# A change to a kernel

A Trainium2 kernel in Tile. Each change is traced through the code before it is run; then its result is given, and at the end why.

## The inputs

From the reference program:

~~~python
D_MODEL = 2048
BATCH = 1
SEQ = 256
DEPTH = 1
GRID_W = 64
GM_GROUPS = 8
GM_HEAD = 128
GM_WIDTH = GM_GROUPS * GM_HEAD
CHUNK = 128
NA_HEADS = 16
NA_HEAD_DIM = 64
NA_WIDTH = NA_HEADS * NA_HEAD_DIM
NA_KR = 8
NA_KC = 16
N_BRANCH = 2
IN_COLS = 2 * GM_WIDTH + 3 * NA_WIDTH + N_BRANCH * D_MODEL
D_FF = 5504
CONV_W = 3
RMS_EPS = 1e-6
LN_EPS = 1e-5
NEG_INF = -1e30
kernel_name = "hybrid_gmlp_natten_convffn_encoder"
_drawn_inputs = setup_inputs
def setup_inputs(seed: int = 0) -> dict:
    key = jax.random.key(seed)
    ks = jax.random.split(key, 17)
    f32 = jnp.float32
    n = lambda k, s: jax.random.normal(k, s, f32)
    return {
        "x": n(ks[0], (BATCH, SEQ, D_MODEL)),
        "norm_mix": 1.0 + 0.1 * n(ks[1], (DEPTH, D_MODEL)),
        "w_in": n(ks[2], (DEPTH, D_MODEL, IN_COLS)) * D_MODEL ** -0.5,
        "gm_ln_g": 1.0 + 0.1 * n(ks[3], (DEPTH, GM_WIDTH)),
        "gm_ln_b": 0.01 * n(ks[4], (DEPTH, GM_WIDTH)),
        "gm_w_s": n(ks[5], (DEPTH, GM_GROUPS, CHUNK, CHUNK)) * CHUNK ** -0.5,
        "gm_b_s": 1.0 + 0.1 * n(ks[6], (DEPTH, GM_GROUPS, CHUNK)),
        "na_rpb": 0.5 * n(ks[7], (DEPTH, NA_HEADS, 2 * NA_KR - 1, 2 * NA_KC - 1)),
        "w_branch": n(ks[8], (DEPTH, GM_WIDTH + NA_WIDTH, D_MODEL)) * GM_WIDTH ** -0.5,
        "w_out": n(ks[9], (DEPTH, D_MODEL, D_MODEL)) * D_MODEL ** -0.5,
        "norm_ffn": 1.0 + 0.1 * n(ks[10], (DEPTH, D_MODEL)),
        "w_up": n(ks[11], (DEPTH, D_MODEL, 2 * D_FF)) * D_MODEL ** -0.5,
        "conv_k": n(ks[12], (DEPTH, CONV_W, 2 * D_FF)) * CONV_W ** -0.5,
        "conv_b": 0.01 * n(ks[13], (DEPTH, 2 * D_FF)),
        "w_down": n(ks[14], (DEPTH, D_FF, D_MODEL)) * D_FF ** -0.5,
        "norm_final": 1.0 + 0.1 * n(ks[15], (D_MODEL,)),
    }
def setup_inputs(seed=0):
    import zlib
    import numpy as np
    out = dict(_drawn_inputs(seed))
    spreads = {}
    factors = {'gm_ln_b': 8.0, 'conv_b': 8.0}
    for name, (base, spread) in spreads.items():
        noise = np.random.default_rng([zlib.crc32(name.encode()), seed]).standard_normal(out[name].shape)
        drawn = base * np.exp(spread * noise) if base else spread * noise
        out[name] = __import__('jax').numpy.asarray(drawn.astype(out[name].dtype))
    for name, factor in factors.items():
        out[name] = (out[name] * factor).astype(out[name].dtype)
    return out
~~~

## The kernel

This version passes the check below. Parts that the changes do not touch are left out, as marked.

~~~python
from contextlib import ExitStack
import concourse.bass as bass
import concourse.tile as tile
from concourse import mybir
from concourse._compat import with_exitstack
from concourse.masks import make_identity
F32 = mybir.dt.float32
BF16 = mybir.dt.bfloat16
F32R = mybir.dt.float32r
AF = mybir.ActivationFunctionType
OP = mybir.AluOpType
AX = mybir.AxisListType
PSUM = bass.MemoryType.PSUM
T = 256
D = 2048
NT = T // 128
KD = D // 128
GMW = 1024
GMG = 8
HEADS = 16
NAW = 1024
DFF = 5504
NF = DFF // 128
IN_COLS = 2 * GMW + 3 * NAW + 2 * D
U0, V0, Q0, K0, VA0, GA0, GB0 = 0, 1024, 2048, 3072, 4096, 5120, 7168
RPB_R, RPB_C = 15, 31
NEG = -1e30
ROWS = T // 64
NBLK = 4
WIN = 32
WIN0 = (0, 8, 24, 32)
UNION = 40
HPG = 4
RUN = (ROWS - 1) * RPB_C + WIN
RMS_EPS = 1e-6
LN_EPS = 1e-5
LOAD_AHEAD = 5
SPLIT_AHEAD = 3
WAKE = 9
V_QUADS, V_ORDER = ((5,), (0, 1, 6, 7, 8, 9, 10, 11, 12, 13, 2, 3, 4, 5, 14, 15))
VA_QUADS, VA_ORDER = ((2, 4, 6), (6, 7, 0, 1, 2, 3, 10, 11, 4, 5, 14, 15, 12, 13, 8, 9))
X_TURN = ((0, 0), (3, 1), (4, 2), (5, 3), (1, 4), (2, 5), (6, 6), (7, 9))
SPLIT_TO = (2, 4, 4, 7, 8, 8, 11, 12, 12)
STATS_AT, NORM_AT, LN_AT, LATE_AT, ATTN_AT = ((7, 8, 10, 11, 13, 14, 15, 16), 17, 31, 33, 2)
LOAD_ROWS, LOAD_WS, LOAD_LN, LOAD_LATE = ((8, 11, 14, 17), 30, (24, 26, 28), 20)
GELU_AT = (21, 18)
X_SUMS = ((1, 5, 6), (2, 12, 13), (6, 18, 19))
# ... lines 48 to 59 stand in the diff
OUT_QUADS = ((1, 2, 3, 4, 5),) * 2
OUT_ORDER = ((10, 11, 0, 1, 6, 7, 2, 3, 8, 9, 4, 5, 12, 13, 14, 15),) * 2
OUT_SET = 3
OUT_JOB = (10, (15, 15, 15, 15), (17, 20))
OUT_SPLIT = ({3: (16, 14), 4: (5, 5)}, {3: (12, 10), 4: (12, 10)})
TURN_X2 = (13, 1)
Y_GAP = 224
PAD = 16
DOWN_PAIRS = (3, 5, 6, 7, 9, 10, 11, 13, 14, 15, 17, 18, 19)
DOWN_QUADS = (DOWN_PAIRS, (2, 4, 5, 6, 8, 9, 10, 12, 13, 14, 16, 17, 18))
DOWN_SPLIT = (6, 10, 14, 18)
DOWN_JOBS = ((1, 3), (5, 7), (9, 11), (13, 17))
FIN_AT = 36
@with_exitstack
def trunk_kernel(ctx, tc, x, x_t, vecs, w_in, ln_g, ln_b, w_st, b_s, rpb, w_branch, w_out, w_up, w_down,
                 norm_final, out):
    nc = tc.nc
    ctx.enter_context(tc.manual_schedule())
    def pool(name, side="left", bufs=1, space=None):
        kw = {} if space is None else {"space": space}
        st = ExitStack()
        p = st.enter_context(tc.tile_pool(name=name, bufs=bufs, side=side, reuse_waits="tile", **kw))
        return p, st
    def keep(name, side="left", bufs=1, space=None):
        p, st = pool(name, side, bufs, space)
        ctx.push(st)
        return p
    psum = keep("psum", bufs=8, space=PSUM)
    const = keep("const")
    wpool = keep("weights")
    tmp = keep("tmp")
    hpool = keep("hT")
    turns, turns_st = pool("turns")
    turns = {"p": turns}
    ypool, y_st = pool("yT", "right")
    junk = tmp.tile([128, 512], F32, name="junk")
    def bank():
        return psum.tile([128, 512], F32, name="bank")
    pieces = []
    def plan(src, row0, nk, blocks):
        first = len(pieces)
        for k in range(0, nk, 2):
            pieces.append((src, row0 + k * 128, min(2, nk - k), blocks, 128 * src.shape[-1]))
        return first
    def plan_wide(src, row0, order, c0):
        first = len(pieces)
        for k in order:
            pieces.append((src, row0 + k * 128, 2, (c0, 512, 1, 0), 512))
        return first
    raw, split_t = {}, {}
    whole, units, halved = {}, {}, set()
    n_loaded = [0]
    n_split = [0]
    def load_to(n):
        while n_loaded[0] < min(n, len(pieces)):
            i = n_loaded[0]
            n_loaded[0] += 1
            if i in preload:
                for f in preload[i]:
                    f()
            src, r0, kn, (c0, cn, nb, cs), step = pieces[i]
            if i in halved:
                kn = 1
            w = wpool.tile([128, 2, 512], F32, name="wraw", bufs=LOAD_AHEAD)
            ld = src.shape[-1]
            if i == 0:
                for k in range(kn):
                    nc.sync.dma_start(w[:, k, :cn], src[r0:r0 + 128, c0 + k * step:c0 + k * step + cn])
            elif nb == 1:
                nc.sync.dma_start(
                    w[:, :kn, :cn],
                    bass.AP(tensor=src.tensor, offset=src.offset + r0 * ld + c0,
                            ap=[[ld, 128], [step, kn], [1, cn]]))
            else:
                for b in range(nb):
                    nc.sync.dma_start(
                        w[:, :kn, b * cn:(b + 1) * cn],
                        bass.AP(tensor=src.tensor, offset=src.offset + r0 * ld + c0 + b * cs,
                                ap=[[ld, 128], [step, kn], [1, cn]]))
            raw[i] = w
            if i in whole:
                whole[i] = w
    def split_to(n):
        while n_split[0] < min(n, len(pieces)):
# ... lines 144 to 150 left out
            def part(k):
                nc.scalar.activation(h[:, k, :m], w[:, k, :m], AF.Copy)
                nc.vector.tensor_sub(l[:, k, :m], w[:, k, :m], h[:, k, :m].bitcast(F32))
            if i in units:
                part(slice(0, units[i]))
            elif i == 1:
                part(slice(0, 1))
                part(slice(1, 2))
            elif i:
                part(slice(0, kn))
            else:
                part(slice(0, 1))
                x_split(1)
                part(slice(1, 2))
# ... lines 165 to 167 left out
    def at(i, f):
        tasks.setdefault(i, []).append(f)
# ... lines 170 to 188 left out
    def spread_products(g, ps, i, h, l):
        kind, n0, nk, m, acts, done = g
        k0 = 2 * (i - n0)
        def high(k):
            for b, p in enumerate(ps):
                nc.tensor.matmul(p, h[:, k - k0, b * 128:(b + 1) * 128], acts(k), start=k == 0, stop=k == nk - 1)
        def low(k):
            for b, p in enumerate(ps):
# ... lines 197 to 208 left out
    def products(g, ps, i, b, h, l):
        kind, n0, nk, m, acts, done = g
        k0 = 2 * (i - n0)
        for kk in range(min(2, nk - k0)):
            k = k0 + kk
            a = acts(k)
            st, sp = k == 0, k == nk - 1
# ... lines 216 to 218 left out
            nc.tensor.matmul(p, xh, h[:, kk, :m], start=st, stop=False)
# ... lines 220 to 222 left out
    def run_group(g, by_block=0):
# ... lines 224 to 226 left out
        ps = None
        for i in range(n0, n1 - by_block):
            begin(i)
            h, l = split_t.pop(i)
            if ps is None:
                ps = [bank() for _ in range(nblk)]
# ... lines 233 to 246 left out
    def wide(src, row0, order, c0, acts, quads, room, done, sums=None, stored=None, split=None, late=False, lead=4, behind=()):
        n0 = plan_wide(src, row0, order, c0)
        boxes = {}
        for q in quads:
# ... lines 251 to 266 left out
            halves = late and q == quads[0]
            at(i - 3, lambda i=i, b=b, halves=halves: weight_sums(i, b, room, halves))
            if halves:
                at(i - 2, lambda b=b: b.pop("rest")())
            at(i - (1 if q in behind else 2), lambda b=b: weight_sums_split(b, room))
        return ("wide", n0, order, acts, quads, boxes, done)
    def sum_acts_at(i, j, box, pair, room, name, early=False):
        at(i, lambda: act_sums(pair(), box, room, early))
        at(j, lambda: act_sums_split(box, room, name))
    def triple(p, x, h, l, st, sp, **kw):
        xh, xl = x
        nc.tensor.matmul(p, xh, h, start=st, stop=False, **kw)
        nc.tensor.matmul(p, xl, h, start=False, stop=False, **kw)
        nc.tensor.matmul(p, xh, l, start=False, stop=sp, **kw)
    def act_blocks(w, a11, a21, a12, a22):
        s3, n1, p2, s4 = (w[:, n * 128:(n + 1) * 128] for n in range(4))
        nc.vector.tensor_sub(s3, a11, a21)
        nc.vector.tensor_sub(n1, a22, a21)
        nc.vector.tensor_add(p2, n1, a11)
        nc.vector.tensor_sub(s4, a12, p2)
    def act_sums(a, box, room, early):
        w = room("f", F32)
        f = w[:, 0].rearrange("p (k t) -> p k t", k=2)
        if early:
            for kk in range(2):
                nc.scalar.activation(f[:, kk], xr[:, 2 * a + kk], AF.Copy, scale=gmix[:, 2 * a + kk:2 * a + kk + 1])
        else:
            nc.vector.tensor_add(f, a[:, :, 0, :].bitcast(F32), a[:, :, 1, :].bitcast(F32))
        act_blocks(w[:, 1], *(f[:, k, t * 128:(t + 1) * 128] for k in range(2) for t in range(2)))
        box["w"] = w
    def turned_sums(q, box):
        f, w = mg["f", q], out_sums_room("f", F32)
        act_blocks(w[:, 1], *(f[:, n * 128:(n + 1) * 128] for n in range(4)))
        box["w"] = w
    def act_sums_split(box, room, name):
        w = box.pop("w")
        o = room(name, F32R)
        nc.scalar.activation(o[:, 0], w[:, 1], AF.Copy)
        nc.vector.tensor_sub(o[:, 1], w[:, 1], o[:, 0].bitcast(F32))
        box["s"], box["tile"] = sums_of(o), o
    def sums_of(o):
        return [(o[:, 0, n * 128:(n + 1) * 128], o[:, 1, n * 128:(n + 1) * 128]) for n in range(4)]
    def weight_sums(i, box, room, halves=False):
        r0, r1 = whole.pop(i), whole.pop(i + 1)
        t13, t24 = room("t13", F32), room("t24", F32)
        box["w"] = (t13, t24)
        def rest():
            nc.vector.tensor_add(t24[:, 1], t13[:, 0], r1[:, 1])
            nc.vector.tensor_add(t24[:, 0], r1[:, 0], t24[:, 1])
        nc.vector.tensor_add(t13[:, 0], r0[:, 0], r0[:, 1])
        nc.vector.tensor_add(t13[:, 1], r0[:, 1], r1[:, 1])
        if halves:
            box["rest"] = rest
        else:
            rest()
    def weight_sums_split(box, room):
        u = []
        for name, t in zip(("13", "24"), box.pop("w")):
            h, l = room("h" + name, F32R), room("l" + name, F32R)
            nc.scalar.activation(h, t, AF.Copy)
            nc.vector.tensor_sub(l, t, h.bitcast(F32))
            u.append((h, l))
        split_sums(box, u)
    def split_sums(box, u):
        box["t"] = {1: [x[:, 0] for x in u[0]], 3: [x[:, 1] for x in u[0]],
                    2: [x[:, 1] for x in u[1]], 4: [x[:, 0] for x in u[1]]}
    def run_wide(g, tail=0):
        kind, n0, order, acts, quads, boxes, done = g
        n1 = n0 + len(order)
        P = C = None
        begun = set()
        def first(t, c):
            new = (t, c) not in begun
            begun.add((t, c))
            return new
        def x_of(k, t):
            a = acts(k)
            return a[:, 0, t * 128:(t + 1) * 128], a[:, 1, t * 128:(t + 1) * 128]
        def plain(i, t, c):
            h, l = split_t[i]
            added = tail and (t, c) == (NT - 1, 1)
            kw = {"skip_group_check": True} if added else {}
            triple(C[t][c], x_of(order[i - n0], t), h[:, c], l[:, c], first(t, c), i == n1 - 1, **kw)
# ... lines 350 to 356 stand in the diff
                for t, c in ((0, 0), (0, 1), (1, 0), (1, 1)) if i > 1 else ((0, 0), (1, 0), (0, 1), (1, 1)):
                    plain(i, t, c)
                split_t.pop(i)
                continue
# ... lines 361 to 367 stand in the diff
                triple(C[0][0], x_of(k1, 0), h1[:, 0], l1[:, 0], first(0, 0), False)
                triple(C[0][1], boxes[q]["acts"]["s"][3], h1[:, 1], l1[:, 1], first(0, 1), False)
                split_t.pop(i)
                split_t.pop(i + 1)
                continue
            S, W = boxes[q]["acts"]["s"], boxes[q]["t"]
            triple(P[1], S[1], *W[1], st, sp)
            triple(P[3], S[0], *W[3], st, sp)
            triple(P[2], S[2], *W[2], st, sp)
            triple(C[1][0], x_of(k1, 1), *W[4], first(1, 0), False)
            if sp:
                done[0](P, i)
        if not tail:
            done[1](C, n1)
            return
        for t in range(NT):
            for c in range(2):
                for i in range(n1 - tail, n1):
                    if t == 0 and c == 0:
                        begin(i)
                    plain(i, t, c)
                done[1](C, t, c)
    def finish_tasks():
        i = cur[0] + 1
        while any(tasks.values()):
            run_tasks(i)
            i += 1
    idle = hpool.tile([128, 2 * 2 * T * 2], BF16, name="h7")
    nc.vector.memset(idle[:, :512], 1.0)
    ident = const.tile([128, 128], F32)
    make_identity(nc, ident)
    xin, xin_st = pool("xin")
    xs = xin.tile([128, NT, D], F32)
    xall = xin.tile([128, KD + KD * T], F32, name="xr")
    gmix, xr = xall[:, :KD], xall[:, KD:].rearrange("p (k t) -> p k t", t=T)
    def load_x(c0, n):
        nc.sync.dma_start(xs[:, :, c0:c0 + n],
                          bass.AP(tensor=x.tensor, offset=x.offset + c0, ap=[[D, 128], [128 * D, NT], [1, n]]))
    def load_xt(k, n, queue=None):
        c = slice(KD + k * T if k else 0, KD + (k + n) * T)
        (queue or nc.sync).dma_start(xall[:, c], x_t[:, c])
    const.tile([128, PAD], F32, name="pad")
    gffn = const.tile([128, KD], F32)
    ck = const.tile([128, 4, 2 * NF], F32)
    load_xt(0, 1, nc.scalar)
    load_xt(1, 1, nc.scalar)
    def load_late():
        nc.sync.dma_start(gffn, vecs[:, :KD])
        nc.sync.dma_start(ck.rearrange("p a b -> p (a b)"), vecs[:, KD:])
    def load_ws():
        nc.sync.dma_start(gm_pool["wsT"], w_st)
    one = const.tile([128, 1], F32)
    nc.vector.memset(one, 1.0)
    def sqrt_ready():
        nc.scalar.activation(one, one, AF.Sqrt)
    sqrt_ready()
    wake = bank()
    def keep_awake(n):
        for _ in range(n):
            nc.tensor.matmul(wake, idle[:, :128], idle[:, :512], start=True, stop=True)
    keep_awake(WAKE)
    def root(name, ssum, n, eps):
        a, r, s = (const.tile([128, ssum.shape[-1]], F32, name=f"{name}_{c}") for c in "ars")
        nc.vector.tensor_scalar(a, ssum, 1.0 / n, float(eps), op0=OP.mult, op1=OP.add)
        nc.scalar.activation(s, a, AF.Sqrt)
        return a, r, s
    def rstd(name, ssum, n, eps):
        return inverse(*root(name, ssum, n, eps))
    def inverse(a, r, s):
        nc.vector.reciprocal(r, s)
        nc.vector.tensor_mul(s, r, r)
        nc.vector.tensor_mul(s, s, a)
        nc.vector.tensor_scalar(s, s, -0.5, 1.5, op0=OP.mult, op1=OP.add)
        nc.vector.tensor_mul(r, r, s)
        return r
    def bcast_cols(r):
        rb = const.tile([128, T], F32, name="rb")
        p = bank()
        for t in range(NT):
            nc.tensor.matmul(p[:, t * 128:(t + 1) * 128], r[:, t:t + 1].to_broadcast([128, 128]), ident,
                             start=True, stop=True)
        nc.scalar.activation(rb, p[:, :T], AF.Copy)
        return rb
    def split_pair(p, dsts, gs):
        for kk in range(2):
            nc.scalar.activation(dsts[kk][:, 0, :], p[:, kk * T:(kk + 1) * T], AF.Copy,
                                 scale=1.0 if gs is None else gs[:, kk:kk + 1])
        for kk in range(2):
            hi, lo, v = dsts[kk][:, 0, :].bitcast(F32), dsts[kk][:, 1, :], p[:, kk * T:(kk + 1) * T]
            if gs is None:
# ... lines 458 to 460 left out
    def split_plain(p, dst):
        nc.scalar.activation(dst[:, 0, :], p, AF.Copy)
# ... lines 463 to 471 left out
    def x_split(k):
        a, g = xT[k], gmix[:, k:k + 1]
        if k:
            nc.scalar.activation(a[:, 0, :], xr[:, k], AF.Copy, scale=g)
# ... lines 476 to 485 left out
    def open_y():
        late = [n for *_, w, o in GATE_SUMS for n in (w, o)]
# ... lines 488 to 494 left out
        at(Y_LATE, rest)
# ... lines 496 to 498 left out
    def post_sums(P, x, spare):
        p1, p5, p6, p7 = P
        (x11, x12), (x21, x22) = x
        nc.scalar.activation(x11, p1, AF.Copy)
# ... lines 503 to 510 left out
    def ev_v_sums(P, i):
        def go():
            v = gm_pool["v"] = [gm_pool["p"].tile([128, GMW], F32, name=f"vg{t}") for t in range(NT)]
            gm_pool["v4"] = [[v[t][:, c * 512:(c + 1) * 512] for c in range(2)] for t in range(NT)]
            post_sums(P, gm_pool["v4"], junk)
        at(i + 1, go)
    def ev_v(ps, i):
        add_sums(ps, gm_pool["v4"])
        su = gm_pool["sum"] = const.tile([128, NT], F32, name="vsum")
# ... lines 520 to 525 left out
    def ln_stats():
        i = cur[0]
        nm = const.tile([128, NT], F32, name="nmu")
        s2 = const.tile([128, NT], F32, name="vs2")
        s4 = const.tile([128, NT, 2], F32, name="vs4")
        nr = const.tile([128, NT], F32, name="nmr")
# ... lines 532 to 570 left out
    def combine(ps):
        outs = []
        bs = []
        for p in ps:
            t = turns["p"].tile([128, T], F32, name="tb", bufs=3)
            nc.scalar.activation(t, p[:, T:], AF.Copy)
# ... lines 577 to 582 left out
    def mix(g):
        end_mix()
        p = bank()
# ... lines 586 to 596 left out
    def ev_va_sums(P, i):
        def go():
            va = at_pool["va"] = [first_room(n, F32) for n in ("t13", "t24")]
            at_pool["va4"] = [[v[:, c] for c in range(2)] for v in va]
            post_sums(P, at_pool["va4"], junk)
        at(i + 1, go)
    def ev_va(ps, i):
        add_sums(ps, at_pool["va4"])
        va = at_pool["va"]
        def scale():
            for t in range(NT):
                nc.scalar.activation(va[t], va[t], AF.Copy, scale=st1["r"][:, t:t + 1])
# ... lines 609 to 621 left out
    def ev_qk(j):
        def done(ps, i):
            a = combine(ps)
            rows_of = (slice(0, 64), slice(64, 128))
            def spread(b):
# ... lines 627 to 632 left out
                for s in range(2):
# ... lines 634 to 636 left out
                    nc.scalar.activation(packed(qs[own]), in_blocks(q[own]), AF.Copy)
                    nc.scalar.activation(ks[own], k[own], AF.Copy)
                    nc.scalar.activation(ks[oth], k[own], AF.Copy)
# ... lines 640 to 648 left out
    def bias_start(i, g):
        A = at_pool["p"]
        runs = []
        def load(b, r):
            t, half = divmod(b, 2)
            if b % 2 == 0 and r == 0:
                runs.append(A.tile([128, HPG, 128], F32, name=f"run{t}"))
            nc.gpsimd.dma_start(
                runs[t][half * 64 + r:half * 64 + 64:ROWS, :, :RUN],
# ... lines 658 to 660 left out
        def keep_window(b):
            t, half = divmod(b, 2)
            own = slice(half * 64, (half + 1) * 64)
# ... lines 664 to 669 left out
            def select(dst, src, n, side):
                sign, base, k0, k1 = side
                nc.gpsimd.affine_select(out=dst[:, :, k0:k1], in_=src[:, :, k0:k1] if src is dst else src,
# ... lines 673 to 690 left out
    def attend(hp, i):
        A = at_pool["p"]
        box = {}
        def scores():
            Q, K, KL = at_pool.pop(("qk", hp))
            pp = [bank() for _ in range(2)]
            for s in range(2):
                for t in range(NT):
                    o = pp[s][:, t * ROWS * UNION:(t + 1) * ROWS * UNION].rearrange("p (r c) -> p r c", r=ROWS)
                    c, k0 = slice(t * 128, (t + 1) * 128), WIN0[2 * t]
                    for n, k in enumerate((K[s], KL[s])):
# ... lines 702 to 705 left out
            for s in range(2):
                for half in range(2):
                    own = slice(half * 64, (half + 1) * 64)
                    v = pp[s][own, :NT * ROWS * UNION].rearrange("p (t r c) -> p t r c", t=NT, c=UNION)
                    nc.vector.scalar_tensor_tensor(
                        sc[own, s].rearrange("p t (r c) -> p t r c", c=WIN), v[:, :, :, half * 8:half * 8 + WIN], 0.125,
                        bias[own, :, (2 * hp + s) % HPG].rearrange("p t (r c) -> p t r c", c=WIN),
                        op0=OP.mult, op1=OP.add)
            mx = const.tile([128, 2, NT], F32, name="mx", bufs=2)
            sm = const.tile([128, 2, NT], F32, name="sm", bufs=2)
            nc.vector.tensor_reduce(mx, sc, axis=AX.X, op=OP.max, negate=True)
            box.update(p=sc, mx=mx, sm=sm)
            if hp % 2 and hp < HEADS // 2 - 1:
                bias_start(cur[0] + 1, hp // 2 + 1)
        def soft():
            sc, mx, sm = box["p"], box["mx"], box["sm"]
            for s in range(2):
                for t in range(NT):
                    nc.scalar.activation(sc[:, s, t, :], sc[:, s, t, :], AF.Exp, bias=mx[:, s, t:t + 1],
                                         accum_out=sm[:, s, t:t + 1])
            nc.vector.reciprocal(sm, sm)
        def weigh():
            sc, sm = box["p"], box["sm"]
            for s in range(2):
                for t in range(NT):
                    nc.scalar.activation(sc[:, s, t, :], sc[:, s, t, :], AF.Copy, scale=sm[:, s, t:t + 1])
        def turn():
            sc = box["p"]
            pT = A.tile([128, 2, NT, 128], F32, name="pT", bufs=1)
            pp = bank()
            for s in range(2):
                for t in range(NT):
                    c = (s * NT + t) * 128
                    nc.tensor.transpose(pp[:, c:c + 128], sc[:, s, t, :], ident)
            nc.scalar.activation(pT.rearrange("p a b c -> p (a b c)"), pp, AF.Copy)
            box["pT"] = pT
        def apply():
            pT = box["pT"]
            pp = bank()
            for b in range(NBLK):
                for s in range(2):
                    h, q = 2 * hp + s, (b % 2) * 64
                    nc.tensor.matmul(pp[s * 64:(s + 1) * 64, b * 64:(b + 1) * 64],
                                     at_pool["v"][:, b, h * 64:(h + 1) * 64], pT[:, s, b // 2, q:q + 64],
                                     start=True, stop=True, skip_group_check=True)
            at_pool["done"] = at_pool.get("done", 0) + 1
            y = yT[GMG + hp]
            nc.scalar.activation(in_blocks(y[:, 0, :]), packed(pp[:, :T]), AF.Copy)
            nc.vector.tensor_sub(in_blocks(y[:, 1, :]), packed(pp[:, :T]), in_blocks(y[:, 0, :]).bitcast(F32))
        at(i, scores)
        at(i + 1, soft)
        at(i + 3, weigh)
        at(i + 5, turn)
        at(i + 8, apply)
    mg = {}
    def gate_tile(br):
        mg["t", br] = mg["p"].tile([128, NT, 1024], F32, name=f"g{br}")
    def ev_gate(br, j):
        def done(ps, i):
            if j == 0:
                gate_tile(br)
            g = mg[br, j] = mg["t", br][:, :, j * 512:(j + 1) * 512]
            for t in range(NT):
                nc.scalar.activation(g[:, t, :], ps[t], AF.Sigmoid, scale=st1["r"][:, t:t + 1])
        return done
    def ev_gate_sums(br):
        def done(P, i):
            def go():
                gate_tile(br)
                mg["x", br] = [[mg["t", br][:, t, c * 512:(c + 1) * 512] for c in range(2)] for t in range(NT)]
                post_sums(P, mg["x", br], junk)
            at(i + 1, go)
        return done
    def ev_gate_wide(br):
        def done(ps, i):
            g = mg["t", br]
            add_sums(ps, mg["x", br])
            def sigmoid():
                for t in range(NT):
                    nc.scalar.activation(g[:, t, :], g[:, t, :], AF.Sigmoid, scale=st1["r"][:, t:t + 1])
            at(i + 1, sigmoid)
            for c in range(2):
                mg[br, 2 + c] = g[:, :, c * 512:(c + 1) * 512]
        return done
    def ev_branch(br, j):
        def done(ps, i):
            g = mg[br, j]
# ... lines 793 to 801 stand in the diff
        for c in range(half * 4, half * 4 + 4):
# ... lines 803 to 821 stand in the diff
        def done(P, i):
            x2 = rs["x2"]
            p1, p5, p6, p7 = P
            x11, x12, x21, x22 = (x2[:, t, c * 512:(c + 1) * 512] for t in range(2) for c in (j, j + 1))
            m = {}
            def first_half():
                ab, cd = room("t13", F32), room("t24", F32)
                m["v"], m["u3"], m["w"] = cd[:, 0], cd[:, 1], ab[:, 0]
                nc.scalar.activation(ab[:, 0], p1, AF.Copy)
                nc.vector.tensor_add(x11, p1, x11)
                nc.vector.tensor_sub(ab[:, 1], ab[:, 0], p6)
                nc.vector.tensor_add(m["v"], p5, ab[:, 1])
                nc.vector.tensor_add(m["u3"], p7, ab[:, 1])
                nc.vector.tensor_add(m["w"], p5, m["u3"])
            def second_half():
                nc.vector.tensor_sub(x12, x12, m["v"])
                nc.vector.tensor_add(x21, x21, m["u3"])
                nc.vector.tensor_sub(x22, x22, m["w"])
            at(i + 1, first_half)
            at(i + 2, second_half)
        return done
    def load_residual(j):
        nc.gpsimd.dma_start(rs["x2"][:, :, j * 512:(j + 1) * 512],
                            bass.AP(tensor=x.tensor, offset=x.offset + j * 512,
                                    ap=[[D, 128], [128 * D, NT], [1, 512]]))
    def ev_out(g):
        def done(ps, i):
            x2 = rs["x2"]
            for t in range(NT):
                for c in range(2):
                    v = x2[:, t, (2 * g + c) * 512:(2 * g + c + 1) * 512]
                    nc.vector.tensor_add(v, ps[t][c], v)
            def squares(j):
                for t in range(NT):
                    nc.scalar.activation(junk, x2[:, t, j * 512:(j + 1) * 512], AF.Square,
                                         accum_out=rs["ss"][:, t, j:j + 1])
            for c in range(2):
                at(i + TURN_X2[g] + c, lambda j=2 * g + c: turn_x2(j))
                at(i + 3 + c, lambda j=2 * g + c: squares(j))
            if g == 1:
                at(i + 5, norm2)
        return done
    def norm2():
        s = const.tile([128, NT], F32, name="ss2")
        nc.vector.tensor_reduce(s, rs["ss"], axis=AX.X, op=OP.add)
        r = rstd("n2", s, D, RMS_EPS)
        at(cur[0] + 3, lambda: rs.__setitem__("rb", bcast_cols(r)))
    def turn_x2(j):
        x2 = rs["x2"]
        for k2 in range(2):
            p = bank()
            for kk in range(2):
                c = j * 4 + k2 * 2 + kk
                for t in range(NT):
                    nc.tensor.transpose(p[:, kk * T + t * 128:kk * T + (t + 1) * 128],
                                        x2[:, t, c * 128:(c + 1) * 128], ident)
            k = j * 4 + k2 * 2
            rs["h", k], rs["h", k + 1] = new_pair(hpool, f"h{k // 2}")
            split_pair(p, (rs["h", k], rs["h", k + 1]), gffn[:, k:k + 2])
    ff = {}
    def ev_up(f0, nb):
        def done(ps, i):
            n = nb
            a = []
            own = {}
            for p in ps:
                t = turns["p"].tile([128, T], F32, name="tb", bufs=3)
                nc.scalar.activation(t, p[:, T:], AF.Copy)
                u = turns["p"].tile([128, T], F32, name="ta", bufs=6)
                nc.vector.tensor_add(u, p[:, :T], t)
                a.append(u)
            def conv(b):
                c = []
                for u, ch in ((a[b], f0 + b), (a[n + b], NF + f0 + b)):
                    nc.vector.tensor_mul(u, u, rs["rb"])
                    v = ff["p"].tile([128, T], F32, name="tc", bufs=4)
                    nc.scalar.activation(v, u, AF.Identity, scale=ck[:, 1, ch:ch + 1], bias=ck[:, 3, ch:ch + 1])
                    c.append((u, v, ch))
                for u, v, ch in c:
                    nc.vector.scalar_tensor_tensor(v[:, 1:], u[:, :T - 1], ck[:, 0, ch:ch + 1], v[:, 1:],
                                                   op0=OP.mult, op1=OP.add)
                    nc.vector.scalar_tensor_tensor(v[:, :T - 1], u[:, 1:], ck[:, 2, ch:ch + 1], v[:, :T - 1],
                                                   op0=OP.mult, op1=OP.add)
                at(cur[0] + 1, lambda: gate(b, c[0][1], c[1][1]))
            def gate(b, g, v):
                nc.scalar.activation(g, g, AF.Silu)
                nc.vector.tensor_mul(g, g, v)
                at(cur[0] + 1, lambda: split_plain(g, ff["a"][f0 + b]))
                own[b] = g
                if b and f0 // 2 in ff["kept"]:
                    at(cur[0] + 2, sums)
                    at(cur[0] + 3, sums_split)
            def sums():
                own["w"] = ff["more"].tile([128, 512], F32, name="sw")
                act_blocks(own["w"], *(own[k][:, t * 128:(t + 1) * 128] for k in range(2) for t in range(2)))
            def sums_split():
                o = ff["more"].tile([128, 2, 512], F32R, name="so")
                split_plain(own["w"], o)
                nc.gpsimd.dma_start(ff["kept"][f0 // 2], o.bitcast(F32))
            at(i + 1, lambda: conv(0))
            if n > 1:
                at(i + (5 if f0 + 3 == NF else 3), lambda: conv(1))
        return done
    fin = {}
    def add_down(p, t, j):
        x2 = rs["x2"]
        c = slice(j * 512, (j + 1) * 512)
        nc.vector.tensor_add(x2[:, t, c], p, x2[:, t, c])
    def columns_of(t, j):
        return rs["x2"][:, t, j * 512:(j + 1) * 512]
    def square_columns(t, j, v=None):
        nc.scalar.activation(junk, columns_of(t, j) if v is None else v, AF.Square, accum_out=fin["ss"][:, t, j:j + 1])
    def scale_columns(t, j):
        c = rs["x2"][:, t, j * 512:(j + 1) * 512]
        nc.vector.tensor_mul(c, c, fin["g", j])
    def ev_down(ps, i):
        for j in range(2):
            for t in range(NT):
                add_down(ps[t][j], t, j)
        def squares(j):
            for t in range(NT):
                square_columns(t, j)
        def columns(j):
            for t in range(NT):
                scale_columns(t, j)
            at(cur[0] + 3, fin["load"])
        for j in range(2):
            at(i + 2 + j, lambda j=j: squares(j))
            at(i + 4 + j, lambda j=j: columns(j))
    def finish_start():
        fin["part"] = const.tile([128, NT], F32, name="part")
        nc.vector.tensor_reduce(fin["part"], fin["ss"][:, :, 0:2], axis=AX.X, op=OP.add)
        nc.vector.tensor_scalar(fin["part"], fin["part"], 1.0 / D, RMS_EPS, op0=OP.mult, op1=OP.add)
    def finish(ps, t, c):
        x2 = rs["x2"]
        last = t == NT - 1 and c == 1
        if c == 0:
            fin["y", t] = hpool.tile([128, 2, 512], F32, name=f"h{t}")
        y, g = fin["y", t], fin["g", 2 + c]
        if last:
            square_columns(t, 2 + c, ps[t][c])
        else:
            add_down(ps[t][c], t, 2 + c)
            square_columns(t, 2 + c)
            nc.vector.tensor_mul(y[:, c], columns_of(t, 2 + c), g)
        if c == 0:
            if t:
                fin["out"]()
            else:
                p = ps[NT - 1][1]
# ... lines 972 to 978 stand in the diff
        a, r, q, e, both = (const.tile([128, 1], F32, name=f"{n}3{t}") for n in "arqeb")
        nc.scalar.activation(q, ss, AF.Sqrt, scale=1.0 / D, bias=pt)
        nc.vector.tensor_scalar(a, ss, -0.5 / D, fin["half", t], op0=OP.mult, op1=OP.add)
        nc.vector.reciprocal(r, q)
        nc.vector.scalar_tensor_tensor(e, r, r, a, op0=OP.mult, op1=OP.mult)
        nc.vector.tensor_scalar(both, e, 1.5, r, op0=OP.add, op1=OP.mult)
        v = x2[:, t]
        def put(c0, c1, queue=nc.sync):
            queue.dma_start(out[0, t * 128:(t + 1) * 128, c0:c1], v[:, c0:c1])
        def scale(c0, c1, u=None):
            w = v[:, c0:c1]
            nc.vector.tensor_scalar(w, w if u is None else u, both, None, op0=OP.mult)
        def write():
            scale(0, 1024)
            scale(1536, D, y[:, 1])
            nc.scalar.activation(v[:, 1024:1536], y[:, 0], AF.Copy, scale=both)
            put(0, 1024)
            put(1536, D)
            put(1024, 1536)
        def write_last():
            nc.scalar.activation(v[:, 1024:1536], y[:, 0], AF.Copy, scale=both)
            nc.scalar.activation(v[:, 768:1024], v[:, 768:1024], AF.Copy, scale=both)
            scale(0, 768)
            put(0, 768)
            nc.vector.scalar_tensor_tensor(v[:, 1536:], ps[t][c], both, g, op0=OP.mult, op1=OP.mult)
            put(1536, D)
            put(768, 1536, nc.scalar)
        if last:
            write_last()
        else:
            fin["out"] = write
    w_in2 = w_in[0]
    w_br, w_o, w_u, w_d = w_branch[0], w_out[0], w_up[0], w_down[0]
    xt = lambda k: xT[k]
    s_room = {}
    def sums_room(name, dt):
        return s_room["p"].tile([128, 2, 512], dt, name=name)
    xsq = const.tile([128, NT, 4], F32)
    def x_root():
        s = const.tile([128, NT], F32, name="ss1")
        nc.vector.tensor_reduce(s, xsq, axis=AX.X, op=OP.add)
        st1["root"] = root("n1", s, D, RMS_EPS)
    def x_norm():
        st1["r"] = inverse(*st1["root"])
    at(NORM_AT, x_root)
    first_sums = {2 * q: {} for q, _, _ in X_SUMS}
    g_v = wide(w_in2, 0, V_ORDER, V0, xt, V_QUADS, first_room, (ev_v_sums, ev_v), first_sums)
    g_va = wide(w_in2, 0, VA_ORDER, VA0, xt, VA_QUADS, first_room, (ev_va_sums, ev_va), first_sums)
    for n, (q, i, j) in enumerate(X_SUMS):
        sum_acts_at(i, j, first_sums[2 * q], lambda q=q: q,
                    lambda name, dt, i=i: first_room("s2" if name == "f" and i < 16 else name, dt), f"s{n}", True)
    g_u = [stationary(w_in2, 0, KD, U0 + j * 512, 512, 1, 0, xt, ev_u(j)) for j in range(2)]
    def g_qk(j):
        return stationary(w_in2, 0, KD, Q0 + j * 256, 256, 2, K0 - Q0, xt, ev_qk(j))
    def g_gate(br, j):
        return natural(w_in2, 0, KD, (GA0, GB0)[br] + j * 512, 512, xt, ev_gate(br, j))
    def g_branch(br, j):
        return natural(w_br, br * 1024, 8, j * 512, 512, lambda k: yT[br * 8 + k], ev_branch(br, j))
    g_at = [g_qk(0), g_gate(0, 0), g_qk(1), g_gate(1, 0), g_qk(2), g_gate(0, 1), g_qk(3), g_gate(1, 1),
            g_branch(0, 0), g_branch(0, 1)]
    g_m = [g_branch(1, 0), g_branch(1, 1)]
    m_sums = {2 * q: {} for q in OUT_PAIRS}
    g_kept, x_kept = {}, {}
    gate_turn, gate_held = [0], {}
    def split_read(kept, g, tile_of, queue=nc.gpsimd):
        def read(pair, box, n):
            u = box.setdefault("u", [])
            u.append([tile_of(pair, p + n) for p in "hl"])
            for t, src in zip(u[-1], kept[pair, g][n]):
                queue.dma_start(t.bitcast(F32), src)
            if len(u) == 2:
                split_sums(box, u)
        return read
    def kept_sums(pair, box):
        held = [s for p, s in gate_held.values() if p == pair]
        if held:
            box["s"] = held[0]
            return
        n = GATE_TILES[gate_turn[0]]
        gate_turn[0] += 1
# ... lines 1059 to 1062 left out
    g_gw = [wide(w_in2, 0, GATE_ORDER[br], (GA0, GB0)[br] + 1024, xt, GATE_QUADS[br], sums_room,
                 (ev_gate_sums(br), ev_gate_wide(br)), stored=kept_sums, lead=2, behind=((), (0,))[br],
                 split=(GATE_SPLIT[br], split_read(g_kept, br, lambda pair, name: sums_room("k" + name, F32R), nc.sync)))
            for br in range(2)]
    g_m2 = [g_branch(br, j) for j in (2, 3) for br in range(2)]
    out_room = {n: f"h{m}" for m, n in enumerate(("s0", "s1", "s2", "s3", "h13", "l13", "h24", "l24"))}
# ... lines 1069 to 1072 left out
    def split_ahead(src, kept, room, high, queue, pair, g, c0, load_at, adds, splits, later, raw=None, last=False):
# ... lines 1074 to 1082 left out
        def split(c):
            w = box["w"][:, c:c + 2]
            h = box[c] = room().tile([128, 2, 512], F32R, name=high(c))
            nc.scalar.activation(h, w, AF.Copy)
# ... lines 1087 to 1099 left out
    def split_rows(name, pair, g):
        return {m: [dram.tile([128, 2, 512], F32, name=f"{name}_{h}{m}_{pair}_{g}") for h in "hl"]
# ... lines 1102 to 1107 left out
    g_o = [wide(w_o, 0, OUT_ORDER[g], g * 1024, lambda k: mg["mT"][k], OUT_QUADS[g], sums_room,
                (ev_sums(2 * g, sums_room), ev_out(g)), m_sums, split=(OUT_SPLIT[g], split_read(t_kept, g, out_split_tile)), late=g == 0) for g in range(2)]
    dram = keep("dram", space=bass.MemoryType.DRAM)
    for n, (pair, g) in enumerate((pair, g) for g in range(2) for pair in OUT_SPLIT[g]):
# ... lines 1112 to 1115 left out
    for n, (pair, br) in enumerate((pair, br) for br in range(2) for pair in GATE_SPLIT[br]):
# ... lines 1117 to 1123 left out
    for n, q in enumerate(GATE_KEPT):
        at(KEEP_AT[n], lambda q=q: keep_sums(q))
    for q in GATE_KEPT + GATE_MADE:
        x_kept[q] = dram.tile([128, 2, 512], F32, name=f"xsums{q}")
    def sums_job(q, i, j, tiles):
# ... lines 1129 to 1135 left out
        def split():
            w, o = box["w"], box["o"]
            nc.scalar.activation(o[:, 0], w[:, 1], AF.Copy)
# ... lines 1139 to 1149 left out
    sums_job(GATE_MADE[-1], g_at[8][1] + GATE_LATE, g_at[8][1] + GATE_LATE + 1, in_jobs)
    for n, q in enumerate(OUT_PAIRS):
        i = g_m2[0][1] + OUT_SUMS[n]
        at(i, lambda n=n, q=q: turned_sums(q, m_sums[2 * q]))
# ... lines 1154 to 1158 left out
    h_room = {n: f"h{i}" for i, n in enumerate(("t13", "t24", "h13", "h24", "l13", "l24", "s0", "s1"))}
# ... lines 1160 to 1186 left out
    for n, (c, _) in enumerate(X_TURN[2:]):
        preload.setdefault(n + 4, []).append(lambda c=c: load_xt(2 * c, 2))
    for n, i in enumerate(LOAD_ROWS):
# ... lines 1190 to 1196 left out
        at(i, lambda c=c: x_chunk(c))
    def x_stats(c, t):
        nc.scalar.activation(junk, xs[:, t, c * 512:(c + 1) * 512], AF.Square, accum_out=xsq[:, t, c:c + 1])
    for n, i in enumerate(STATS_AT):
        at(i, lambda n=n: x_stats(*divmod(n, 2)))
# ... lines 1202 to 1210 left out
    for n, (dst, src) in enumerate(((gm_pool["g"], ln_g), (gm_pool["b"], ln_b),
# ... lines 1212 to 1215 left out
    def open_attn():
        xin_st.close()
        A, at_pool["st"] = pool("attn")
# ... lines 1219 to 1233 left out
    mg["p"], mg_st = pool("merge", "right")
    mg["fp"], f_st = pool("turned", "right")
# ... lines 1236 to 1241 left out
    at_pool["st"].close()
# ... lines 1243 to 1247 left out
    for g in g_gw:
# ... lines 1249 to 1251 left out
    s_room["p"], s_room["st"] = pool("sums")
    for g in g_m2:
        run_group(g)
    rs["ss"] = const.tile([128, NT, 4], F32, name="ss_2")
# ... lines 1256 to 1269 left out
    s_room["st"].close()
    for half in (1, 0):
        mg["m_st", half].close()
# ... lines 1273 to 1279 left out
    def open_conv():
        ff["p"], fc["st"] = pool("conv", "right")
# ... lines 1282 to 1290 left out
    def open_fin():
        fc["st"].close()
        fin["p"], fin_st = pool("fin", "right")
        ctx.push(fin_st)
        for _ in range(2):
            load_fin()
    fin["ss"] = const.tile([128, NT, 4], F32, name="ss_3")
    at(g_dn[0][1] + FIN_AT, open_fin)
    def load_fin():
        j = fin["next"] = fin.get("next", -1) + 1
        fin["g", j] = fin["p"].tile([128, 512], F32, name="gfin", bufs=2)
        nc.gpsimd.dma_start(fin["g", j], bass.AP(tensor=norm_final.tensor, offset=norm_final.offset + j * 512,
                                                 ap=[[0, 128], [1, 512]]))
    fin["load"] = load_fin
# ... lines 1305 to 1312 left out
def kernel(**inputs):
# ... lines 1314 to 1331 left out
    for i, (shape, dtype) in enumerate(_OUTS):
# ... lines 1333 to 1339 left out
~~~

## The check

Each version is built for the chip and then run in the instruction-level simulator with its race detector on. The run must end, and the outputs must be finite and agree with the reference within bounds. A version can fail by a data race, a semaphore race, a deadlock, NaN or inf, wrong values, a read of memory that it has not written, or a refusal by the build. The simulator fills memory that was never written with NaN and refuses most reads of bytes that still belong to an earlier tile. Tile gives a tile its slot at its first write; tiles of one tag take their slots in the order in which the code first writes them, while other ready work may be reordered; a deadlock over slots is found when the kernel is built.

## Change 1, to the kernel above

~~~diff
--- before.py
+++ after.py
@@ -48,12 +48,12 @@
 GATE_KEPT, GATE_MADE = (1, 2, 6), (0, 3, 4)
 GATE_QUADS = ((0, 1, 2, 4, 5, 6),) * 2
 GATE_ORDER = ((2, 3, 0, 1, 4, 5, 10, 11, 12, 13, 6, 7, 8, 9, 14, 15), (8, 9, 6, 7, 12, 13, 14, 15, 2, 3, 0, 1, 4, 5, 10, 11))
-GATE_SPLIT = ({0: (2, 4, 3), 3: (2, 3, 2)}, {3: (2, 3, 3), 0: (2, 1, 1)})
+GATE_SPLIT = ({0: (2, 4, 3), 3: (2, 3, 2)}, {3: (2, 2, 2), 0: (2, 1, 1)})
 GATE_TILES = (0, 1, 2, 0, 1, 2, 2, 1, 0)
 GATE_FIRST = (40, (44, 46, 48, 48), (49, 51))
 GATE_JOB = (3, (6, 6, 7, 7), (9, 12))
 GATE_SUMS = ((0, 38, 40, "y4", "y5"), (3, 39, 40, "y6", "y7"))
-GATE_LATE, Y_LATE = 7, 44
+GATE_LATE, Y_LATE, TURN_LATE = 7, 44, 2
 KEEP_AT = (22, 25, 29)
 OUT_PAIRS = (0, 1, 2, 3, 4)
 OUT_SUMS = (1, 3, 6, 9, 13)
@@ -350,7 +350,10 @@
         for i in range(n0, n1 - tail):
             begin(i)
             q, r = divmod(i - n0, 2)
-            if C is None:
+            if C is None and q in quads:
+                c = [bank() for _ in range(8)]
+                P, C = [c[0], c[3], c[5], c[4]], [c[1:3], c[6:]]
+            elif C is None:
                 c = [bank() for _ in range(4)]
                 C = [c[:2], c[2:]]
             if q not in quads:
@@ -361,7 +364,7 @@
             st, sp = q == quads[0], q == quads[-1]
             k, k1 = order[2 * q:2 * q + 2]
             if r == 0:
-                if st:
+                if P is None:
                     P = [bank() for _ in range(4)]
                 (h0, l0), (h1, l1) = split_t[i], split_t[i + 1]
                 triple(P[0], x_of(k, 0), h0[:, 0], l0[:, 0], st, sp)
@@ -793,9 +796,13 @@
             for t in range(NT):
                 nc.vector.tensor_mul(g[:, t, :], ps[t], g[:, t, :])
             if br == 1:
+                both = [g[:, t, :] for t in range(NT)]
+                if j == 1:
+                    both = [room_f(2 + t) for t in range(NT)]
+                mg["both", j] = both
                 for t in range(NT):
-                    nc.vector.tensor_add(g[:, t, :], g[:, t, :], mg[0, j][:, t, :])
-                at(i + 1 if j == 3 else g_gw[1][1] - 1 if j == 1 else i + 2, lambda: turn_m(j))
+                    nc.vector.tensor_add(both[t], g[:, t, :], mg[0, j][:, t, :])
+                at(i + 1 if j == 3 else g_m2[0][1] + TURN_LATE if j == 1 else i + 2, lambda: turn_m(j))
         return done
     def open_m(half):
         p, mg["m_st", half] = pool(f"mT{half}")
@@ -803,19 +810,23 @@
             mg["mT"] += new_pair(p, f"m{c}")
             mg["pairs"].append(pair_of[p, f"m{c}"])
     mg["mT"], mg["pairs"] = [], []
+    def room_f(q):
+        if ("f", q) not in mg:
+            mg["f", q] = mg["fp"].tile([128, 512], F32, name=f"f{q}")
+        return mg["f", q]
     def turn_m(j):
-        g = mg[1, j]
-        for k2 in range(2):
-            p = bank()
+        g = mg["both", j]
+        ps = [bank() for _ in range(2)]
+        for k2, p in enumerate(ps):
             for kk in range(2):
                 c = k2 * 2 + kk
                 for t in range(NT):
                     nc.tensor.transpose(p[:, kk * T + t * 128:kk * T + (t + 1) * 128],
-                                        g[:, t, c * 128:(c + 1) * 128], ident)
+                                        g[t][:, c * 128:(c + 1) * 128], ident)
+        for k2, p in enumerate(ps):
             k = j * 4 + k2 * 2
             if k // 2 in OUT_PAIRS:
-                f = mg["f", k // 2] = mg["fp"].tile([128, 512], F32, name=f"f{k // 2}")
-                nc.scalar.activation(f, p, AF.Copy)
+                nc.scalar.activation(room_f(k // 2), p, AF.Copy)
             split_pair(p, mg["mT"][k:k + 2], None)
     rs = {}
     def ev_sums(j, room):
@@ -972,7 +983,7 @@
                 nc.vector.tensor_add(p, p, columns_of(NT - 1, 3))
             pt = fin["pt", t] = const.tile([128, 1], F32, name=f"p3{t}")
             nc.vector.tensor_scalar(pt, fin["ss"][:, t, 2:3], 1.0 / D, fin["part"][:, t:t + 1], op0=OP.mult, op1=OP.add)
-            half = fin["half", t] = const.tile([128, 1], F32, name=f"h3{t}")
+            half = fin["half", t] = fin["part"][:, t:t + 1]
             nc.vector.tensor_scalar(half, pt, -0.5, None, op0=OP.mult)
             return
         pt, ss = fin["pt", t], fin["ss"][:, t, 3:4]
~~~

### Trace

1. The hunks, in order.
- `GATE_SPLIT`: pair 3 of branch 1 goes from (2, 3, 3) to (2, 2, 2); scheduling offsets. `TURN_LATE = 2` is new.
- `run_wide`: when the first piece lies in a quad, eight `bank` tiles are made at once; P takes indices 0, 3, 5, 4 and C takes 1, 2, 6, 7.
- `if st:` becomes `if P is None:`.
- `ev_branch`: for j = 1 the branch sum goes to `room_f(2)`, `room_f(3)`; `turn_m(1)` moves from `g_gw[1][1] - 1` to `g_m2[0][1] + 2`.
- `room_f` caches the tiles f{q}; `turn_m` does all transposes into two banks, then evacuates.
- `finish`: `half` aliases `fin["part"][:, t]` in place of tile `h3{t}`.

2. Which groups take the eight-bank branch? At the first piece q = 0. `V_QUADS` (5), `VA_QUADS` (2, 4, 6), `OUT_QUADS` (1..5) and both `DOWN_QUADS` lack 0. Only the two `g_gw` groups hold it. Before the change these made C as four tiles, then P as four, in the same trip, so the total is still eight. For the other groups P is None exactly until `quads[0]`, so the new test equals `st`.

3. Order of first writes, creation index in brackets. Trip r = 0 of q = 0: P[0] (c0), then C[0][0] (c1), C[0][1] (c2), with a line between them left out. Trip r = 1: P[1] (c3), P[3] (c4), P[2] (c5), C[1][0] (c6). With P = [c0, c3, c5, c4], P[2] is c5 and P[3] is c4, which matches. C[1][1] (c7) is first written by `plain` at q = 3, the first non-quad, with `first(1, 1)` true, so `start` is set. Creation order now equals write order. Each accumulator owns a whole bank, so no `first_mm` clears another group's bits. The Trainium skill, PSUM — Partial Sum Buffer, states that such a clear covers the bank and quadrants written.

4. Can the eight slots deadlock? Slots come at the first write. At the start of g_gw[1], C of g_gw[0] is freed by `add_sums` in `ev_gate_wide`, called at the end of the group. P of g_gw[0] is freed by `post_sums` at i + 1 after q = 6 (piece n0 + 13), so at n0 + 14. All readers are traced before g_gw[1] writes. Seven banks are live until q = 3 and eight from then to q = 6, so no task may take a bank in that stretch. The old `turn_m(1)` at `g_gw[1][1] - 1` took two banks at the last piece of g_gw[0]; it has left that place, which lowers the demand.

5. Banks at the new place of `turn_m(1)`. g_m2[0] is a `natural` group with nk = 8: four pieces, with `ps[t]` for two t, so two banks. At piece n0 + 2 these two are live. P of g_gw[1] went at its n0 + 14, C at its end. `turn_m(1)` adds two: four of eight. For `turn_m(2)` at i + 2 after g_m2[1], two plus two again. `turn_m(3)` falls at i + 1 after g_m2[3], in the first pieces of g_o[0], where q = 0 is plain: four C banks plus two makes six, and both turned banks are read inside `turn_m`. No cycle arises.

6. Why must the sum leave `g`? `gate_tile(br)` makes a new tile under tag `g{br}`, one buffer, in `ev_gate_sums` at the end of g_gw[br]. A late read of the old `g1` at g_m2[0] + 2 would hold the slot that the new `g1` needs earlier. After the change the last readers of the j = 1 halves of old `g0` and `g1` are the two `tensor_add(both[t], g[:, t, :], mg[0, j][:, t, :])` lines at the end of g_m[1], before g_gw. `turn_m(0)` still reads old `g1` at i + 2 after g_m[0], unchanged. The slot is free in time.

7. Tiles f2 and f3, shape [128, 512]. Write one: `both[0]` = f2 holds tokens 0..127, `both[1]` = f3 tokens 128..255, columns 512..1023, fully written by VectorE. `mg["fp"]` exists then: `turn_m(0)` already uses it at i + 2 after g_m[0], no later than about the end of g_m[1], and the pool opens at top level beside `merge`. In `turn_m(1)`, k2 = 0 reads c = 0, 1 of both tiles and k2 = 1 reads c = 2, 3. Then k = 4 gives `room_f(2)` and k = 6 gives `room_f(3)`, both overwritten by ScalarE. Had the copy into f2 stood between k2 = 0 and k2 = 1, c = 2, 3 of f2 would be lost. The split into two loops traces all eight transposes first, and Tile orders the later write after those reads on the same tile. Operands are fp32 SBUF into TensorE and PSUM into ScalarE, all legal. Both inputs of the add start at partition 0.

8. Consumers of the moved turn. `turned_sums(q, ...)` runs at `g_m2[0][1] + OUT_SUMS[n]`: q = 0 at +1, q = 1 at +3, q = 2 at +6, q = 3 at +9, q = 4 at +13. f2 and f3 now exist early, so a read before the turn would take untransposed data silently. The turn is at +2, ahead of +6 and +9. f0 and f1 come from `turn_m(0)`. f4: `turn_m(2)` with `done` near +7 or +8, plus 2, before +13, as before. `mg["mT"][4:8]` belong to half 0 (m0..m3), which `turn_m(0)` needed earlier; the matmuls on them start in g_o, sixteen pieces after g_m2[0] begins.

9. Space. f2 and f3 are the same two tags of pool `turned`; tags `h30`, `h31` go. No growth. The close of `f_st` is left out, but `turn_m(2)`, which runs later, still makes f4 in that pool, so the pool is open at +2.

10. `half` over `part`. For each t at c = 0, `pt` is computed from `fin["part"][:, t:t + 1]`, then `half = -0.5 * pt` overwrites that column. Both are VectorE and tracked by Tile: a write after read on `part`, a read after write on `pt`. t = 1 reads column 1, which t = 0 did not touch. At c = 1, `a` reads `fin["half", t]` as an fp32 pointer scalar at a 4-byte offset; `Sqrt` takes `pt` as bias, not `part`. No printed line reads `part` afterwards.

11. `GATE_SPLIT`. The lines that use the three numbers (251 to 266) are left out. `read` builds `box["t"]` only after two calls, and its DMAs read DRAM pool tiles that Tile tracks. The values 2 and 2 lie within the range the other entries use, (2, 1, 1) to (2, 4, 3), which proves nothing about the slot reuse of the `k` tags. The printed lines show no fault here.

12. Weighing. No step reached a failure. The riskiest new access is the overwrite of f2 and f3 while they are transpose sources, closed by the second `for k2, p in enumerate(ps)` loop, which follows all transposes; the stale-content risk is closed by `TURN_LATE` = 2 lying below `OUT_SUMS` 6 and 9. The remaining doubt is a slot deadlock from the `GATE_SPLIT` timing in unprinted lines. The version is expected to pass.

Verdict before the run: it passes the check (chance of passing: 77 in 100).

### Result

The version passed the check. It also gave the right result on a Trainium2 chip.

## Why change 1 passed

A near version deadlocked:

~~~text
DeadlockException: Deadlock detected!
Tile g1_4983 (needed by I-4984, InstActivation from kernel.py::505) is waiting for a slot of tag 'g1' (without tag= or offset=, a tile's tag is its name) of pool 'merge' (bufs=1); all of that tag's slots are held by g1_2688.
Tile bank_5040 (needed by I-5042, InstMatmult from kernel.py::219) is waiting for a slot of tag 'bank' (without tag= or offset=, a tile's tag is its name) of pool 'psum' (bufs=8); all of that tag's slots are held by bank_4683, bank_4684, bank_4685, bank_4686, bank_4687, bank_4688, bank_4689, bank_4690.
[cut]
~~~

From that version to this one:

~~~diff
--- before.py
+++ after.py
@@ -797,6 +797,10 @@
                 nc.vector.tensor_mul(g[:, t, :], ps[t], g[:, t, :])
             if br == 1:
+                both = [g[:, t, :] for t in range(NT)]
+                if j == 1:
+                    both = [room_f(2 + t) for t in range(NT)]
+                mg["both", j] = both
                 for t in range(NT):
-                    nc.vector.tensor_add(g[:, t, :], g[:, t, :], mg[0, j][:, t, :])
+                    nc.vector.tensor_add(both[t], g[:, t, :], mg[0, j][:, t, :])
                 at(i + 1 if j == 3 else g_m2[0][1] + TURN_LATE if j == 1 else i + 2, lambda: turn_m(j))
         return done
@@ -807,17 +811,21 @@
             mg["pairs"].append(pair_of[p, f"m{c}"])
     mg["mT"], mg["pairs"] = [], []
+    def room_f(q):
+        if ("f", q) not in mg:
+            mg["f", q] = mg["fp"].tile([128, 512], F32, name=f"f{q}")
+        return mg["f", q]
     def turn_m(j):
-        g = mg[1, j]
-        for k2 in range(2):
-            p = bank()
+        g = mg["both", j]
+        ps = [bank() for _ in range(2)]
+        for k2, p in enumerate(ps):
             for kk in range(2):
                 c = k2 * 2 + kk
                 for t in range(NT):
                     nc.tensor.transpose(p[:, kk * T + t * 128:kk * T + (t + 1) * 128],
-                                        g[:, t, c * 128:(c + 1) * 128], ident)
+                                        g[t][:, c * 128:(c + 1) * 128], ident)
+        for k2, p in enumerate(ps):
             k = j * 4 + k2 * 2
             if k // 2 in OUT_PAIRS:
-                f = mg["f", k // 2] = mg["fp"].tile([128, 512], F32, name=f"f{k // 2}")
-                nc.scalar.activation(f, p, AF.Copy)
+                nc.scalar.activation(room_f(k // 2), p, AF.Copy)
             split_pair(p, mg["mT"][k:k + 2], None)
     rs = {}
~~~

The easiest break was the move of `turn_m(1)` to `g_m2[0][1] + TURN_LATE`. The deciding rule comes from the message: tag `g1` of pool `merge` has one slot, so a new `g1` cannot be written while the old one has a reader left.

In the near version the j = 1 sum stayed in `g`, and `turn_m` read `g = mg[1, j]`, the old `g1`, after `g_gw[1]`. The new tile `g1_4983`, the one `gate_tile(br)` makes in `ev_gate_sums` (line 505 of the message counts out to `nc.scalar.activation(x11, p1, AF.Copy)` in `post_sums`), waited for the slot held by `g1_2688`. `post_sums` could not copy P out, and the `add_sums` of C target the same tile, so `bank_4683` to `bank_4690`, likely the eight banks of `g_gw[1]`, stayed held. `bank_5040` got no slot, and the transposes that would free the old `g1` come later still. The build gave no program.

The line that breaks the cycle is `both = [room_f(2 + t) for t in range(NT)]`. The j = 1 columns of the old `g1` are last read by `tensor_add(both[t], ...)`, before `g_gw`. The scheduling line `g_m2[0][1] + TURN_LATE` stands in both versions.

This reuse brings a second risk: f2 and f3 are transpose sources and copy targets. The second `for k2, p in enumerate(ps)` loop puts both copies after all eight transposes. No run with this reuse but without that split is shown.

The trace in hindsight. Step 6 decided it: it named the one slot of `g1` and the `tensor_add` that frees it, which is the cycle in the near version's message. Steps 7 and 8 closed the reuse of f2 and f3. Step 3 is false in one detail: no line is left out there, since `triple(C[0][0], ...)` directly follows `triple(P[0], ...)`; the write order it gives is right. Step 11 rested on left-out lines; the pass settles its `GATE_SPLIT` doubt, since a slot deadlock would have stopped the build. Steps 5, 7 and 9 leaned on unprinted lines: the bank count of `natural` groups, which groups run after pool `turned` opens, and where it closes. Step 12 ranked the f2 overwrite as riskiest, while the near version failed on the `g1` slot.

To carry over. When a read of a pool tile is moved later, check whether a new tile of the same one-slot tag is first written before that read; if so, and that read must wait on the write, as here through the banks, the build deadlocks unless the data leaves the old tile first. Where the data is parked in a tile that the same step overwrites, check that all its reads are traced before the overwrite.
